# A change to a kernel

A Trainium2 kernel in raw Bass. Each change is traced through the code before it is run; then its result is given, and at the end why.

## The inputs

From the reference program:

~~~python
D_MODEL = 1024
BATCH = 1
SEQ = 512
DEPTH = 1
DEC_BATCH = 8
DEC_SEQ = 8
PAST_LEN = 4096
PAGE_SIZE = 128
N_META = 16
D_LRU = 1024
LRU_BLOCKS = 16
LRU_BW = D_LRU // LRU_BLOCKS
LRU_CONV = 4
LRU_C = 8.0
ML_HEADS = 4
D_ML = 1024
ML_DH = D_ML // ML_HEADS
MLSTM_CHUNK = 64
D_FF = 2816
FFN_CONV = 3
N_IN = D_LRU + 4 * D_ML + 2 * ML_HEADS + 2 * D_MODEL
EPS = 1e-6
kernel_name = "hawk_mlstm_parallel_gated_convffn_step"
~~~

The reference program's inputs, by name, type and shape:

~~~text
x_prompt: float32 [1, 512, 1024]
x_sample: float32 [8, 8, 1024]
state_lru_conv: float32 [1, 8, 3, 1024]
state_lru_h: float32 [1, 8, 1024]
state_mlstm_C: float32 [1, 8, 4, 256, 256]
state_mlstm_n: float32 [1, 8, 4, 256]
state_mlstm_m: float32 [1, 8, 4]
state_ffn_conv: float32 [1, 8, 2, 5632]
meta_tokens: float32 [16, 1024]
norm1_g: float32 [1, 1024]
w_in: float32 [1, 1024, 7176]
b_in: float32 [1, 7176]
lru_conv_w: float32 [1, 4, 1024]
lru_conv_b: float32 [1, 1024]
lru_w_r: float32 [1, 16, 64, 64]
lru_b_r: float32 [1, 1024]
lru_w_i: float32 [1, 16, 64, 64]
lru_b_i: float32 [1, 1024]
lru_lambda: float32 [1, 1024]
mlstm_head_g: float32 [1, 1024]
w_branch_a: float32 [1, 1024, 1024]
w_branch_b: float32 [1, 1024, 1024]
w_out: float32 [1, 1024, 1024]
norm2_g: float32 [1, 1024]
w_up: float32 [1, 1024, 5632]
ffn_conv_w: float32 [1, 3, 5632]
ffn_conv_b: float32 [1, 5632]
w_down: float32 [1, 2816, 1024]
final_g: float32 [1024]
~~~

## The kernel

This version passes the check below. Parts that the changes do not touch are left out, as marked.

~~~python
import numpy as np
import concourse.bass as bass
from concourse import mybir
from contextlib import ExitStack
F32 = mybir.dt.float32
F32R = mybir.dt.float32r
ALU = mybir.AluOpType
ACT = mybir.ActivationFunctionType
AX = mybir.AxisListType
ds = bass.ds
D = 1024
P = 128
KT = D // P
SEQ, META = 512, 16
TP = SEQ + META
NB, LS = 8, 8
T = TP + NB * LS
# ... lines 18 to 22 left out
TT = -(-T // P)
LAST = T - (TT - 1) * P
TAIL = LAST - NB * LS
NS = NB + 1
HEADS, DH = 4, 256
# ... lines 28 to 82 left out
LRU_TURN = (4, 6, 9, 11, 13, 15, 17, 19)
LRU_EXP = (5, 7, 10, 12, 14, 16, 18, 20)
LRU_ROOT = (6, 8, 12, 14, 16, 18, 21, 21)
LRU_SPLIT = (7, 9, 13, 15, 17, 19, 22, 23)
LRU_SWAP = (0, 6, 7, 9, 12, 14, 16, 18)
U0 = LW - 1
US = U0 + TP
UGR = LW - 1 + LS
UW = US + UGR * NB
UN = UW - (LW - 1)
UH = UN // 2
def proj_slot(h, n):
    return TILES["proj", h, n] % 2 if h else (T_HEAD0 + n) % 2
def main_tile(g):
    if g < 16:
        return T_U + g
    return TILES["proj", 0, g - 16] if g < 24 else T_WA + g - 24
TW = TT * P
# ... lines 101 to 115 stand in the diff
def z_of_keys(kappa):
    h, j = divmod(kappa, NKW)
    return NZ * h + (j + 1 if j < TT else TT + 4 * (j - TT + 1))
T_WB = T_NEXT
T_OUT = T_WB + 8
T_FFN = T_OUT + 8
T_FIN = T_FFN + 2 * B_HALF
FC_SET = P // 18
FC = -(-UPT // FC_SET)
TB = 4 * T
SLOT = 4 * HK * P
WS = P + 16
LINE = 256
SHIFT = 192
UP0 = FW - 1
US0 = UP0 + SEQ
UG = FW - 1 + LS
UW_F = US0 + UG * NS
CV_N = SEQ + UG * NB
# ... lines 135 to 148 left out
class Chain:
# ... lines 150 to 157 left out
    def link(self, ins):
        self(ins)
        self.wait()
    def loop(self, first, last, per, body):
        start = self.n
        with self.eng.Fori(first, last) as i:
# ... lines 164 to 166 left out
            assert self.n == per, (self.n, per)
# ... lines 168 to 174 left out
N0 = TP + PAIR
def flat(ap):
    return ap.rearrange("p o t -> p (o t)")
def hybrid_layer(nc, a, o):
    w_in, b_in = a["w_in"][0], a["b_in"][0]
    ctx = ExitStack()
    with ctx:
        base = 16512
        def sb(name, shape, off, dt=F32):
            return nc.alloc_sbuf_tensor_at(name, shape, dt, offset=base + off)
# ... lines 185 to 187 left out
        o_c = o_a + 16 * TB + LINE
        o_b = o_c + 8 * TB
        o_h = o_b + 8 * TB
        o_p = o_h + 85568
        SB_HEAD = 6 * TB + 10272 + 640
# ... lines 193 to 209 left out
        assert 4 * D * (TT - 1) <= 7 * TB
        x_tok = sb("x_tok", [P, TT, D], o_h)
        SB = SB_HEAD
# ... lines 213 to 215 left out
        assert 4 * D * TT + 128 * KT + 256 + 4 * P <= SB
        rrow = sb("rms_row", [P, T], o_h + 8 * TB)
# ... lines 218 to 220 left out
        k = head_slot("k", [P, 2, TW], 2 * TB)
        so = head_slot("sig_o", [P, 2, T], 2 * TB + 8 * TW)
        kt = head_slot("k_tok", [P, TT, DH], 4 * TB + 8 * TW)
        vt = head_slot("v_tok", [P, TT, VE], 4 * TB + 8 * TW + 5120)
        vl = [sb(f"v_lo{s}", [P, TT, VE], o_h + SB * s + 4 * TB + 8 * TW + 5120, F32R) for s in range(2)]
        assert 4 * TB + 8 * TW + 5120 + 4 * TT * VE <= SB
# ... lines 227 to 235 left out
        th = [sb("lru_tanh0", [P, UN], o_b + 6 * TB), sb("lru_tanh1", [P, UN], r + 40 * UN)]
        us = [sb("uc_swapped0", [P, UN], o_h + 2 * TB + 8 * TW), sb("uc_swapped1", [P, UN], o_h)]
# ... lines 238 to 241 left out
        qe = sb("q_e", [P, 2, T], r)
        cs = sb("c_sample", [P, 4, 2, DH], r + 2 * TB)
        cp0 = sb("c_prompt0", [P, 2, VE], r + 2 * TB + 8192)
        e1 = r + 2 * TB + 10272
        wt1 = sb("w_t1", [P, TW], e1 + TB)
        nt = sb("num_tok", [P, TT, VW], e1 + TB + 4 * TW)
        assert 2 * TB + 10272 + TB + 4 * TW + 4 * TT * VW <= 25152
        qz = sb("q_padded", [P, 2, NB, 32], r + 25152)
        vf = sb("v_feat", [P, 2, TW], r + 27200)
        ebcs = [sb("e_int0", [P, T], r + 32320), sb("e_int1", [P, T], e1)]
        assert 32320 + TB + 2 * SB <= 85568
        late = sb("c_late", [P, 2, 2, DH], o_h + 8 * TB)
        def state(h, idx):
            if idx < 4:
                return cs[:, idx]
            if idx < 6 and h + 1 == HEADS:
                return late[:, idx - 4]
            spare = hb[:, idx + 2] if idx < 6 else vf[:, idx - 6]
            return spare[:, 0:2 * DH].rearrange("p (i v) -> p i v", v=DH)
        end = [SLOT * n + 4 * (D if n < 2 else KT * WS) for n in range(6)]
        qn = sb("q_n", [P, 2, P], end[0])
        pt = sb("p_t", [P, P], end[1])
        nsq = sb("num_sq", [P, DH], end[1] + 512)
        kw = [sb(f"k_w{s}", [P, DH], end[2 + s]) for s in range(3)]
        kh = [sb(f"k_hi{s}", [P, DH], end[2 + s], F32R) for s in range(3)]
        pl = sb("p_lo", [P, P], end[1], F32R)
# ... lines 268 to 279 stand in the diff
        mh = shifted("mh", o_h + SB + LINE - 96)
        ml = shifted("ml", o_h + SB + LINE - 96 + 8 * TB)
        xsq = sb("x_sq", [P, 2, T], o_c)
        rbc = sb("rstd", [P, T], o_c + 2 * TB)
        fout = sb("f_out", [18 * FC_SET, FC, P], o_c + 3 * TB)
        gh = sb("gh", [P, HK, TD], o_h, F32R)
        gl = sb("gl", [P, HK, TD], o_h + HK * TB, F32R)
        r = o_h + 2 * HK * TB
        up = sb("up", [P, 2, UW_F], r)
        cv = sb("conv", [P, 2, CV_N + 4], r + 8 * UW_F)
        r += 8 * UW_F + 8 * (CV_N + 4)
        flast = sb("f_last", [P, UPT, 18], r)
        pr = sb("product", [P, TD], o_c + 3 * TB + 8 * D)
        whi3 = sb("whi_third", [P, HK * P], o_p - 2 * SLOT - 64, F32R)
        wlo3 = sb("wlo_third", [P, HK * P], o_p - SLOT - 64, F32R)
        assert r + 72 * UPT <= o_p - 2 * SLOT - 64
        gate_in_w = stage[:, 0, D + 296:D + 296 + 8 * KT].rearrange("p (k c) -> p k c", c=8)
        gate_z = sb("gate_z", [P, T], o_b + 7 * TB)
# ... lines 298 to 315 left out
        assert 16 * FIN + 4 * D * TT + 12 * TD <= 16 * TB + LINE
# ... lines 317 to 328 left out
        cp = [cp0, sb("c_prompt1", [P, 2, VE], r + 1312)]
# ... lines 330 to 345 left out
        hdram = nc.dram_tensor("head_rows", [DH, TW], F32, kind="Internal").ap()
        kdram, vdram = (nc.dram_tensor(n_, [TW, DH], F32, kind="Internal").ap() for n_ in ("key_rows", "value_rows"))
        mdram = nc.dram_tensor("merged_rows", [P, SPILL[2] - SPILL[0], T - M0], F32, kind="Internal").ap()
# ... lines 349 to 351 left out
        bank = ctx.enter_context(nc.psum_tensor("bank", [P, 4, 512], F32))
# ... lines 353 to 355 left out
        def Y(n):
            return bank[:, n % 2, 0:VE]
        def NU(n):
            return bank[:, n % 2, 400:432]
        ZP = bank[:, 2:4, 0:VE]
# ... lines 361 to 363 left out
        def of(z, t0=0, t1=T):
            return z[:, BEGIN + t0:BEGIN + t1]
        def of_down(z, t0, t1=T):
            return z[:, 512 - HALF_D + t0:512 - HALF_D + t1]
        def of_first(z, t0=0, t1=T):
# ... lines 369 to 417 left out
        scores, p_done = sem("scores"), sem("p_done")
# ... lines 419 to 421 left out
        qe_done, kw_done, y_done, y_evicted, z_done, z_evicted = (
            sem("qe_done"), sem("kw_done"), sem("y_done"), sem("y_evicted"), sem("z_done"),
            sem("z_evicted"))
# ... lines 425 to 427 left out
        head_hi, head_lo = sem("head_hi"), sem("head_lo")
# ... lines 429 to 459 left out
        def _(sp):
# ... lines 461 to 475 left out
            def load_tile(dst, sems, i):
# ... lines 477 to 479 left out
                elif i < TT - 1:
                    sp.dma_start(dst[:, i], xp[P * i - META:P * i - META + P]).then_inc(sems[i], 16)
                else:
                    sp.dma_start(dst[0:TAIL, i], xp[SEQ - TAIL:SEQ]).then_inc(sems[i], 16)
                    sp.dma_start(dst[TAIL:LAST, i], xs).then_inc(sems[i], 16)
            for i in range(2):
                load_tile(x_tok, x_in, i)
            load(1, 1, w_in, slice(0, P))
            load_tile(x_tok, x_in, 2)
            load(2, 0, w_in, slice(P, 2 * P))
# ... lines 490 to 497 left out
            for hf in range(2):
                lo_, hi_ = slice(BW * hf, BW * hf + BW), slice(BW - BW * hf, 2 * BW - BW * hf)
# ... lines 500 to 504 left out
            load(3, 1, w_in, slice(2 * P, 3 * P))
# ... lines 506 to 516 left out
            load(4, 0, w_in, slice(3 * P, 4 * P))
# ... lines 518 to 520 left out
            with nc.allow_non_contiguous_dma(reason="32 single values"):
                sp.dma_start(mst, a["state_mlstm_m"][0].rearrange("b h -> h b")).then_inc(gate_rows_in, 16)
            sp.wait_ge(w_lo, 3)
            load(5, 1, w_in, slice(4 * P, 5 * P))
# ... lines 525 to 528 left out
            def head_col(n):
                h, part, j = n // 8, PARTS[n % 8 // 2], n % 2
                return D * (1 + part) + DH * h + P * j
            def main_load(g):
                b = B_U + g
                sp.wait_ge(w_lo, b - 1)
                if g < 16:
                    c0 = P * g if g < 8 else COL_GA + P * (g - 8)
                    load(b, b % 2, w_in, slice(c0, c0 + P))
                elif g < 24:
                    c0 = head_col(g - 16)
                    load(b, b % 2, w_in, slice(c0, c0 + P))
                else:
                    load(b, b % 2, a["w_branch_a"][0], slice(P * (g - 24), P * (g - 24) + P))
# ... lines 543 to 572 left out
            load_tokens(0, vt[0][:, :, 0:DH], vdram, v_stored, vt_in[0])
# ... lines 574 to 578 left out
            def head_load(n):
# ... lines 580 to 585 left out
                load(b, b % 2, w_in, slice(c0, c0 + P))
            def c_load(h, idx):
                if h:
                    sp.wait_ge(c_out[idx], 16 * h)
                if h + 1 == HEADS and idx in (4, 5):
                    sp.wait_ge(z_evicted, NZ * (HEADS - 1))
                if h + 1 < HEADS and idx >= 6:
                    sp.wait_ge(kv_turned, 4 * (h + 2))
                sp.dma_start(state(h, idx), a["state_mlstm_C"][0, ORDER[idx], h].rearrange("(i p) v -> p i v", p=P)
                             ).then_inc(c_in[idx], 16)
            def c_store(h, idx):
                sp.wait_ge(z_evicted, NZ * h + TT + idx + 1)
                sp.dma_start(o["s_mlstm_C"][0, ORDER[idx], h].rearrange("(i p) v -> p i v", p=P), state(h, idx)
                             ).then_inc(c_out[idx], 16)
            def spread_load(h):
                s = h % 2
                if h >= 2:
                    sp.wait_ge(z_evicted, NZ * (h - 1))
# ... lines 604 to 611 left out
            def spill(f0, f1):
                sp.wait_ge(tile_evicted, T_WA + f1)
                sp.dma_start(mdram[:, f0 - SPILL[0]:f1 - SPILL[0]], merged[:, f0:f1, M0:]
                             ).then_inc(x_spill, 16)
            head_load(8)
            spill(SPILL[0], SPILL[1])
            head_load(9)
            spill(SPILL[1], SPILL[2])
# ... lines 620 to 624 left out
            with nc.allow_non_contiguous_dma(reason="32 single values"):
# ... lines 626 to 629 left out
            def next_load(h, j):
                if h + 1 < HEADS:
                    head_load(8 * (h + 2) + j)
                else:
                    sp.wait_ge(w_lo, B_WB + j - 1)
                    load(B_WB + j, (B_WB + j) % 2, wb, slice(P * j, P * j + P))
# ... lines 636 to 648 left out
            for h in range(HEADS):
                for n in range(2 if h else 3, 8):
                    if h and n == 3:
                        store_heads(h - 1)
                    elif h and n == 4:
# ... lines 654 to 669 left out
                sp.wait_ge(z_evicted, NZ * h + TT)
                sp.dma_start(o["p_mlstm_C"][0, 0, h].rearrange("(i p) v -> p i v", p=P), cp[h % 2][:, :, 0:DH]
                             ).then_inc(cp_out, 16)
                if h + 1 == HEADS:
                    sp.wait_ge(x_spill, 48)
                    sp.dma_start(merged[:, SPILL[0]:SPILL[2], M0:], mdram).then_inc(x_spill, 16)
# ... lines 676 to 678 left out
                if h + 1 < HEADS:
                    load_tokens(h + 1, vt[(h + 1) % 2][:, :, 0:DH], vdram, v_stored, vt_in[(h + 1) % 2])
# ... lines 681 to 689 left out
            for j in (2, 3):
                sp.wait_ge(w_lo, B_WB + j - 1)
                load(B_WB + j, (B_WB + j) % 2, wb, slice(P * j, P * j + P))
# ... lines 693 to 700 left out
            for i in range(2, 4):
                for j in range(2):
                    b = B_WB + 2 * i + j
                    sp.wait_ge(w_lo, b - 1)
                    load(b, (B_WB + j) % 2, wb, slice(256 * i + 128 * j, 256 * i + 128 * j + P))
# ... lines 706 to 775 left out
        def _(pool):
# ... lines 777 to 804 left out
            def lo(b, slot, n):
                pool.wait_ge(w_hi, b)
                pool.tensor_tensor(spaced(wlo[:, slot]), packed(stage[:, slot, 0:n]), spaced(whi[:, slot]).bitcast(F32),
                                   ALU.subtract).then_inc(w_lo, 1)
# ... lines 809 to 816 left out
            pool.tensor_tensor(spaced(wlo3), packed(stage[:, 1, 0:D]), spaced(whi3).bitcast(F32), ALU.subtract
# ... lines 818 to 832 left out
            for s in range(2):
                st(pool.memset(vl[s][:, 0:4, DH:VE].bitcast(F32), 0.0))
                st(pool.memset(vt[s][:, 4, DH:VE], 1.0))
# ... lines 836 to 842 left out
            for i in range(2 * B_HALF):
# ... lines 844 to 846 left out
                if i % B_HALF < 2 * HK:
                    pool.tensor_tensor(spaced(l_), packed(stage[:, b % 2, 0:D]), spaced(w_).bitcast(F32), ALU.subtract
                                       ).then_inc(w_lo, 1)
                else:
                    pool.tensor_tensor(l_, stage[:, b % 2, :], w_.bitcast(F32), ALU.subtract).then_inc(w_lo, 1)
        @block.scalar
        def _(act):
            st = Chain(act, act_step)
            def hi(b, slot, n, t, loaded):
# ... lines 856 to 858 left out
                act.activation(spaced(whi[:, slot]), packed(stage[:, slot, 0:n]), ACT.Copy).then_inc(w_hi, 1)
# ... lines 860 to 879 left out
            def square_tile(i):
                n = P if i < TT - 1 else LAST
# ... lines 882 to 886 left out
            def rms_of(i):
                n = P if i < TT - 1 else LAST
# ... lines 889 to 892 left out
            def scale_tile(i):
                n = P if i < TT - 1 else LAST
                act.wait_ge(rinv_done, i + 1)
                act.activation(x_scaled[i][0:n, :], x_tok[0:n, i], ACT.Copy, scale=rinv[0:n, i:i + 1]).then_inc(xs_act, 1)
            def xn_high(n):
                f, t0, t1 = job(n)
                act.wait_ge(tile_done, T_XN + (n + 1 if n >= 8 else n // 2 * 2 + 2))
                act.activation(xh[:, f, t0:t1], turned(n), ACT.Copy, scale=cols[:, C_N1 + f:C_N1 + f + 1]
                               ).then_inc(xn_hi, 1)
            def x_copy(n):
# ... lines 903 to 905 left out
                act.activation(x_raw[:, f, t0:t1], turned(n), ACT.Copy).then_inc(tile_evicted, 1)
            def columns(t, m0, m1):
                act.wait_ge(tile_done, t + 1)
                for m in range(m0, m1):
                    c0 = 0 if m else C_N2
                    ins = act.activation(cols[:, P * m + c0:P * m + ROWS[m]],
                                         wide[t % 2][:, P * (m - m0) + c0:P * (m - m0) + ROWS[m]], ACT.Copy)
# ... lines 913 to 919 left out
            act.activation(cols[:, C_N1:C_N1 + 8], ring_bank(3)[:, 0:8], ACT.Copy).then_inc(tile_evicted, 1)
# ... lines 921 to 939 left out
            act.activation(spaced(whi3), packed(stage[:, 1, 0:D]), ACT.Copy).then_inc(w_hi, 1)
# ... lines 941 to 949 left out
            act.activation(rms_rows[:, :], bank[0:TT, 0, 0:P], ACT.Copy).then_inc(rms_copied, 1)
# ... lines 951 to 973 left out
            def lru_split(p):
                act.wait_ge(lru_h, p + 1)
                st(act.activation(hh[:, p, 0:TP], uc[:, p, 0:TP], ACT.Copy))
                act.activation(hh[:, p, TP:T].rearrange("p (b l) -> p b l", l=LS),
                               uc_samples(p), ACT.Copy
# ... lines 979 to 995 left out
            def evict_u(g):
# ... lines 997 to 1000 left out
                st(act.activation(u[:, g, U0:US], of(z, 0, TP), ACT.Identity, bias=bias))
                act.wait_ge(tile_evicted, t)
                act.activation(u[:, g, US:UW].rearrange("p (b l) -> p b l", l=UGR)[:, :, LW - 1:],
                               of(z, TP).rearrange("p (b l) -> p b l", l=LS), ACT.Identity, bias=bias
# ... lines 1005 to 1011 left out
            def project(n):
# ... lines 1013 to 1015 left out
                if h == HEADS:
                    jj = n - 8 * HEADS
                    if jj == 0:
                        act.wait_ge(z_evicted, NZ * (HEADS - 1))
                    elif jj == 4:
# ... lines 1021 to 1034 left out
                elif part == 0:
# ... lines 1036 to 1047 left out
            def gate_evict():
# ... lines 1049 to 1051 left out
                act.activation(by_halves(gs[:, 1, :]), bank[32:32 + HEADS, 2:4, 0:T // 2], ACT.Copy
# ... lines 1053 to 1060 left out
            act.activation(by_halves(gate_z[:, :]), bank[:, 2:4, 0:T // 2], ACT.Copy).then_inc(gate_copied, 1)
            for g in range(RAW, 31):
# ... lines 1063 to 1070 left out
                elif g < 16:
# ... lines 1072 to 1075 left out
                elif g < 24:
                    project(g - 16)
                elif g == 24:
                    act.wait_ge(lc_done, 1)
                    st(act.activation(conv_out[:, :], bank2(0)[0:27, :], ACT.Copy))
                    act.activation(h_out[:, :], bank2(1)[0:72, 0:P], ACT.Copy).then_inc(lc_ready, 1)
            act.wait_ge(gt_done, 1)
            act.activation(guard, bank[:, 3, 0:4 * TT], ACT.Exp, scale=-1.0).then_inc(guard_ready, 1)
            spread(0)
            def squares(h, c):
                n = TT * h + c
                act.wait_ge(y_evicted, n + 1)
                if n:
                    act.wait_ge(sq_done, n)
                if h and c == 0:
                    act.wait_ge(var_done, h)
                act.activation(nsq[:, :], nt[:, c, 0:DH], ACT.Square, accum_out=nss[:, c:c + 1]).then_inc(sq_done, 1)
            def hb_split(f):
                act.activation(xh[:, f, M0:], hb[:, f, M0:], ACT.Copy).then_inc(hb_hi, 1)
            def norm_root(h):
                act.wait_ge(var_done, h + 1)
                act.activation(rtok, rtok, ACT.Sqrt).then_inc(root_done, 1)
            def value_hi(h):
                if h == 0:
                    act.wait_ge(x_spill, 48)
# ... lines 1101 to 1113 stand in the diff
            value_hi(0)
            for h in range(HEADS):
# ... lines 1116 to 1122 stand in the diff
                    project_hi(8 * (h + 1) + n)
                    if n == 7 and h + 1 < HEADS:
                        value_hi(h + 1)
                    if n == 5 and h + 1 < HEADS:
                        spread(h + 1)
                    if 1 <= n <= TT:
                        squares(h, n - 1)
                    if n == 6:
                        norm_root(h)
                    if n == 7 and h + 1 == HEADS:
                        for f in range(6):
                            act.wait_ge(x_free, f // 2 + 1)
                            act.wait_ge(head_done, f + 1)
                            hb_split(f)
                    project(8 * (h + 1) + n)
            act.wait_ge(tile_done, T_WB)
            for f in (6, 7):
                act.wait_ge(head_done, 2 * (HEADS - 1) + f - 5)
                hb_split(f)
            hi(B_WB + 1, (B_WB + 1) % 2, D, T_WB, loads_of(B_WB + 1))
            def wb_pair(i):
                for j in range(2):
# ... lines 1145 to 1149 left out
                    act.activation(flat(mh[:, ds(f, 1), M0:]), flat(merged[:, ds(f, 1), M0:]), ACT.Copy).then_inc(m_hi, 1)
            wb_pair(0)
            act.wait_ge(n_turned, 1)
            act.activation(n_rows[:, :], by[0:72, 0:P], ACT.Copy).then_inc(n_ready, 1)
# ... lines 1154 to 1156 left out
            def ffn_hi(i):
# ... lines 1158 to 1161 left out
                if i % B_HALF < 2 * HK:
                    act.activation(spaced(ffn_weight(i)[0]), packed(stage[:, b % 2, 0:D]), ACT.Copy).then_inc(w_hi, 1)
                else:
                    act.activation(ffn_weight(i)[0], stage[:, b % 2, :], ACT.Copy).then_inc(w_hi, 1)
            def out_pair(i, final=False):
                for j in range(2):
# ... lines 1168 to 1176 left out
                    act.activation(flat(xh[:, ds(f, 1), M0:]), flat(resid[:, ds(f, 1), M0:]), ACT.Copy,
# ... lines 1178 to 1187 left out
            for h in range(2):
# ... lines 1189 to 1192 left out
                def product_hi(k_):
                    act.wait_ge(prod_done, HK * h + k_ + 1)
                    act.activation(gh[:, k_], pr[:, :], ACT.Copy).then_inc(g_hi, 1)
# ... lines 1196 to 1209 left out
                else:
                    def square(m):
# ... lines 1212 to 1217 left out
                        act.activation(resid[:, m, META:], resid[:, m, META:], ACT.Copy,
# ... lines 1219 to 1227 left out
                    st(act.activation(flat(fout[:, 0:full]), bank2(0)[0:18 * FC_SET, 0:P * full], ACT.Copy))
                    st.wait()
                    act.activation(fout[0:rest, full], bank2(0)[0:rest, P * full:P * full + P], ACT.Copy
# ... lines 1231 to 1238 left out
            def part_square(m, part):
# ... lines 1240 to 1243 left out
                if m == 6:
                    act.wait_ge(fin_sq, 7 + 2 * part)
                    act.activation(resid[:, 6, t0:t1], resid[:, 6, t0:t1], ACT.Copy, scale=cols[:, C_FG + 6:C_FG + 7]
# ... lines 1247 to 1251 left out
            def scaled_rows(part):
                act.wait_ge(fin_rms, part + 1)
                for j, i in enumerate(final_tiles[part]):
                    n = P if i < TT - 1 else TD - SEQ
                    act.wait_ge(fin_turned, part * (TT - LATE) + j + 1)
                    act.activation(y[0:n, i, 6 * P:D], final(i)[0:n], ACT.Copy, scale=rmsf[0:n, i:i + 1]).then_inc(y_act, 1)
# ... lines 1258 to 1266 left out
        def _(dve):
# ... lines 1268 to 1271 left out
            def square_tile(i, count):
                n = P if i < TT - 1 else LAST
# ... lines 1274 to 1279 left out
            def invert(i):
                n = P if i < TT - 1 else LAST
                dve.wait_ge(rms_done, i + 1)
                dve.reciprocal(rinv[0:n, i:i + 1], rms[0:n, i:i + 1]).then_inc(rinv_done, 1)
            def scale_tile(i, c0, c1):
                n = P if i < TT - 1 else LAST
# ... lines 1286 to 1289 left out
            def xn_low(n):
                f, t0, t1 = job(n)
                dve.wait_ge(xn_hi, n + 1 if n >= 8 else n // 2 * 2 + 2)
                mul_add(xl[:, f, t0:t1], turned(n), cols[:, C_N1 + f:C_N1 + f + 1], xh[:, f, t0:t1].bitcast(F32),
                        ALU.mult, ALU.subtract).then_inc(xn_lo, 1)
# ... lines 1295 to 1369 left out
            sam = slice(TP, T)
# ... lines 1371 to 1383 left out
            def lru_scan(p):
# ... lines 1385 to 1393 left out
                st(cpy(hlast[:, :, p], x[:, TP - 1:UN:UGR]))
            def lru_lo(p):
# ... lines 1396 to 1398 left out
                st(tt(hl[:, p, 0:TP], x[:, 0:TP], hh[:, p, 0:TP].bitcast(F32), ALU.subtract))
                st.wait()
                st.link(tt(rest.rearrange("p (b l) -> p b l", l=LS),
                           uc_samples(p), hh[:, p, TP:T].bitcast(F32).rearrange("p (b l) -> p b l", l=LS),
                           ALU.subtract))
                cpy(hl[:, p, TP:T], rest).then_inc(lru_lo_, 1)
# ... lines 1405 to 1412 left out
            def gates_log():
                log1p_rest(yy, s3, s4, s5, LSE_MID)
                st.link(ts(yy, f_, 0.0, None, ALU.min))
                st.link(tt(f_, yy, s3, ALU.subtract))
# ... lines 1417 to 1428 left out
            def gates_rows():
                A, M, Bc = yy, s4, s3
                st(dve.memset(gq[0:96 + HEADS, TP + PAIR:TW], 0.0))
                st.link(tt(A, Bc, M, ALU.subtract))
# ... lines 1433 to 1435 left out
                st(tt(gq[32:32 + HEADS, 0:N0], ig[:, 0:N0], Bc[:, 0:N0], ALU.subtract))
                st(tt(late_pairs(gq[32:32 + HEADS, N0:TW]), grouped(ig[:, N0:T], PAIR), grouped(Bc[:, N0:T], PAIR),
                      ALU.subtract))
                st(cpy(gq[96:96 + HEADS, 0:N0], M[:, 0:N0]))
                st(cpy(late_pairs(gq[96:96 + HEADS, N0:TW]), grouped(M[:, N0:T], PAIR)))
            def gates_inter():
                A, M = yy, s4
                st(cpy(gq[64:64 + HEADS, 0:P], A[:, 0:P]))
                for c in range(1, TT):
                    e = P * c + (P if c < 4 else TAIL)
                    st(ts(gq[64:64 + HEADS, P * c:e], A[:, P * c:e], M[:, P * c - 1:P * c], None, ALU.add))
# ... lines 1447 to 1449 left out
                st(cpy(mout, M[:, TP - 1:T:LS]))
# ... lines 1451 to 1468 left out
            for g in range(3, 24):
# ... lines 1470 to 1482 left out
                elif g == 20:
                    gates_log_first()
                elif g == 22:
                    log1p_terms(s4, s5, LSE_TERMS - 1, LSE_MID)
                elif g == 23:
# ... lines 1488 to 1523 left out
            def hb_rest(f):
                dve.wait_ge(hb_hi, f + 1)
                tt(xl[:, f, M0:], hb[:, f, M0:], xh[:, f, M0:].bitcast(F32), ALU.subtract).then_inc(hb_lo, 1)
            def turn_blocks(h, src, n):
                dve.wait_ge(tile_evicted, TILES["proj", h, n] + 1)
                if n == 3:
                    dve.wait_ge(k_stored, 16 * 8 * (h + 1))
                elif h > 1:
                    dve.wait_ge(ht_stored, 16 * 8 * (h - 1))
                for j in range(2):
                    dve.transpose(turn_tmp[j], src[:, j, :]).then_inc(kv_turned, 1)
            def gated_head(h):
                dve.wait_ge(ht_in, 48 * (h + 1))
                for f in (2 * h, 2 * h + 1):
                    mul_add(hb[:, f, M0:], hb[:, f, M0:], cols[:, C_HG + f:C_HG + f + 1], so[h % 2][:, f % 2, M0:],
                            ALU.mult, ALU.mult).then_inc(head_done, 1)
            for h in range(HEADS):
                s = h % 2
                ebc, cpr = ebcs[s], cp[s]
                def queries():
                    dve.wait_ge(tile_evicted, TILES["proj", h, 5] + 1)
                    dve.wait_ge(e_done, h + 1)
                    if h == 0:
                        dve.wait_ge(qz_zero, 1)
                        st.link(dve.memset(qe[:, :, TP:T], 0.0))
                    for j in range(2):
                        tt(qe[:, j, P:TP], q[s][:, j, P:TP], ebc[:, P:TP], ALU.mult).then_inc(qe_done, 1)
                def sample_queries():
                    if h == 0:
                        st.wait()
                    for p in range(2):
                        at = PAIR + LS * p
                        tt(qz[:, :, p:NB:2, at:at + LS],
                           q[s][:, :, TP:T].rearrange("p i (j l) -> p i j l", l=PAIR)[:, :, :, LS * p:LS * p + LS],
                           ebc[:, TP:T].rearrange("p (i j l) -> p i j l", i=1, l=PAIR)[:, :, :, LS * p:LS * p + LS]
                           .to_broadcast([P, 2, NB // 2, LS]), ALU.mult).then_inc(qe_done, 1)
                    dve.wait_ge(qe_done, 6 * h + 4)
                    for p in range(2):
                        at = PAIR + LS * p
                        tt(qn[:, :, :].rearrange("p i (j l) -> p i j l", l=2 * PAIR)[:, :, :, at:at + LS],
                           qz[:, :, p:NB:2, at:at + LS],
                           nst[:, 1 + p:NS:2, 2 * h:2 * h + 2].rearrange("p j (i o) -> p i j o", o=1)
                           .to_broadcast([P, 2, NB // 2, LS]), ALU.mult).then_inc(qe_done, 1)
# ... lines 1567 to 1578 stand in the diff
                    tt(cl[:, :, :], cpr[:, :, :], ch[:, :, :].bitcast(F32), ALU.subtract).then_inc(head_lo, 1)
                for c in range(TT):
                    n, kap = TT * h + c, NZ * h + c
                    w = wt[s][:, P * c:P * c + P]
                    dve.wait_ge(scores, n + 1)
                    dve.wait_ge(w_done, n + 1)
# ... lines 1585 to 1597 stand in the diff
                        dve.wait_ge(kw_done, kappa + 1)
                        mul_add(kl[:, :], kt[s][:, c], wcol, kh[kappa % 3][:, :].bitcast(F32), ALU.mult, ALU.subtract
                                ).then_inc(head_lo, 1)
                    def prob_low():
                        dve.wait_ge(head_hi, his(h, "probs", c))
                        tt(pl[:, :], pt[:, :], ph[:, :].bitcast(F32), ALU.subtract).then_inc(head_lo, 1)
                    def update_prompt():
                        dve.wait_ge(z_done, kap + 1)
                        last_ = P * c + (P if c < 4 else TAIL) - 1
                        if c == 0:
                            if h >= 2:
                                dve.wait_ge(cp_out, 16 * (h - 1))
                            cpy(cpr[:, :, :], ZP).then_inc(z_evicted, 1)
                            return
                        dve.wait_ge(z_evicted, kap)
                        mul_add(cpr[:, :, :], cpr[:, :, :], ebc[:, last_:last_ + 1], ZP).then_inc(z_evicted, 1)
                    def update_sample(idx):
                        dve.wait_ge(z_done, kap + idx + 2)
                        C, col = state(h, idx).rearrange("p i v -> p (i v)"), TP + LS * ORDER[idx] + LS - 1
                        mul_add(C, C, ebc[:, col:col + 1], bank[:, idx % 4]).then_inc(z_evicted, 1)
                    def y_evict():
                        dve.wait_ge(y_done, n + 1)
                        cpy(nt[:, c, :], Y(n)[:, 0:VW]).then_inc(y_evicted, 1)
                    if c == 0:
                        dve.wait_ge(kt_in[s], moved(h))
                    if c < 4:
                        if c == 0:
                            value_low()
                        prob_low()
                        keys(c, w[:, P - 1:P])
                        if c == 0:
                            queries()
                        else:
                            query_low(c)
                        if c == 1:
                            sample_queries()
                        elif c == 2 and h + 1 < HEADS:
                            mask_add(h + 1)
                        elif c == 3:
                            if h + 1 < HEADS:
                                turn_blocks(h + 1, k[(h + 1) % 2], 1)
                            if h:
                                gated_head(h - 1)
# ... lines 1641 to 1647 stand in the diff
                        at = PAIR + LS * p + LS - 1
                        st.link(dve.tensor_reduce(wsum[:, p:p + 1], w[:, at:P:2 * PAIR], axis=AX.X, op=ALU.add))
                        keys(TT + p, wsum[:, p:p + 1])
                    update_prompt()
                    nall = nst[:, 1:NS, 2 * h:2 * h + 2]
                    dec = ebc[:, TP + LS - 1:T:LS].rearrange("p (b o) -> p b o", o=1)
                    st.link(tt(ntmp, nall, dec.to_broadcast([P, NB, 2]), ALU.mult))
                    dve.wait_ge(y_done, n + 1)
                    st(tt(nall.rearrange("p (j b) i -> p j b i", b=2), ntmp.rearrange("p (j b) i -> p j b i", b=2),
                          NU(n).rearrange("p (i j b) -> p j b i", i=2, j=4)[:, :, 2:4, :], ALU.add))
                    dve.wait_ge(z_evicted, kap + 1)
                    st(cpy(nst[:, 0, 2 * h:2 * h + 2], cpr[:, :, DH]))
                    st.wait()
                    y_evict()
                    den = nt[:, :, DH]
                    dve.wait_ge(guard_ready, 1)
                    dve.wait_ge(y_evicted, n + 1)
                    st.link(mul_add(ng, den, -1.0, den, ALU.mult, ALU.max))
# ... lines 1666 to 1668 left out
                    mul_add(rtok, nss, 1.0 / DH, ng, ALU.mult, ALU.add).then_inc(var_done, 1)
                    for idx in range(4):
                        update_sample(idx)
                    def scale_tokens():
                        dve.wait_ge(root_done, h + 1)
                        st.link(dve.reciprocal(rtok, rtok))
                        for i in range(TT):
                            ts(nt[:, i, 0:DH], nt[:, i, 0:DH], rtok[:, i:i + 1], None, ALU.mult).then_inc(nt_scaled, 1)
# ... lines 1677 to 1705 left out
            tt(spaced(wlo[:, b % 2]), packed(stage[:, b % 2, 0:D]), spaced(whi[:, b % 2]).bitcast(F32), ALU.subtract).then_inc(w_lo, 1)
            def wb_pair(i):
                for j in range(2):
# ... lines 1709 to 1716 left out
                    tt(flat(ml[:, ds(f, 1), M0:]), flat(m_), flat(mh[:, ds(f, 1), M0:]).bitcast(F32), ALU.subtract
# ... lines 1718 to 1733 left out
            def out_pair(i, more=True):
                for j in range(2):
# ... lines 1736 to 1741 left out
                    mul_add(flat(xl[:, ds(f, 1), M0:]), flat(r_), cols[:, ds(f + C_N2, 1)],
                            flat(xh[:, ds(f, 1), M0:]).bitcast(F32), ALU.mult, ALU.subtract).then_inc(x2_lo, 1)
# ... lines 1744 to 1762 left out
            for h in range(2):
                def evict_up(k_, j):
# ... lines 1765 to 1768 left out
                    st(tt(grouped(U[:, US0:UW_F - UG], UG)[:, :, FW - 1:], grouped(of(z, TP), LS),
                          grouped(rbc[:, TP:T], LS), ALU.mult))
                    tt(U[:, 0:US0], of(z, M0, TP), rbc[:, M0:TP], ALU.mult).then_inc(tile_evicted, 1)
# ... lines 1772 to 1776 left out
                def conv(k_, j):
                    ft = k_ + HK * h + UPT // 2 * j
                    U, c_ = up[:, j], cv[:, j, 0:CV_N]
                    w = [cols[:, C_FCW[m] + ft:C_FCW[m] + ft + 1] for m in range(FW)]
                    bias = cols[:, C_FCB + ft:C_FCB + ft + 1]
                    st.link(ts(c_, U[:, 0:CV_N], w[0], bias, ALU.mult, ALU.add))
                    st.link(mul_add(c_, U[:, 1:1 + CV_N], w[1], c_))
                    ins = mul_add(c_, U[:, 2:2 + CV_N], w[2], c_)
# ... lines 1785 to 1796 left out
                def product_lo(k_):
                    dve.wait_ge(g_hi, HK * h + k_ + 1)
                    tt(gl[:, k_], pr[:, :], gh[:, k_].bitcast(F32), ALU.subtract).then_inc(g_lo, 1)
# ... lines 1800 to 1875 left out
        def _(pe):
# ... lines 1877 to 1906 left out
            def turn(n, i):
                f, t0, t1 = job(n)
                m = P if i < TT - 1 else LAST
# ... lines 1910 to 1923 left out
            def gate_products():
                pe.wait_ge(w_lo, 4)
                pe.wait_ge(tile_evicted, T_U + 2)
                for hf in range(2):
                    for kk in range(KT):
                        j = kk % 4
                        last = pe.matmul(bank[32 * j:32 * j + 32, 2 + hf, 0:T // 2], gate_w[:, kk, :],
                                         x_raw[:, kk, T // 2 * hf:T // 2 * hf + T // 2], start=kk < 4, stop=kk >= 4,
                                         tile_position=(0, 32 * j), skip_group_check=True)
# ... lines 1933 to 1997 left out
            def lru_gates(p):
# ... lines 1999 to 2013 left out
                A, B = slice(0, BW), slice(BW, P)
                for hf in range(2):
                    c_ = slice(UH * hf, UH * hf + UH)
                    for g, k_, m_ in ((0, A, A), (0, B, B), (1, A, B), (1, B, A)):
                        x_ = us[p % 2][k_, c_] if g else uc[k_, p, c_]
                        last = pe.matmul(bank[m_, 2 * g + hf, 0:UH], bd[g][k_, p, m_], x_, start=True, stop=True,
                                         tile_position=(k_.start, m_.start), skip_group_check=True)
                last.then_inc(lru_ps, 1)
            for g in range(RAW + 1, 16):
                if g in LRU_TURN:
                    lru_gates(LRU_TURN.index(g))
                elif g == 3:
# ... lines 2026 to 2042 left out
            for n in range(8):
                if 16 + n in LRU_TURN:
                    lru_gates(LRU_TURN.index(16 + n))
                fill(0, n)
            for f in range(8):
# ... lines 2048 to 2054 left out
                elif f == 6:
# ... lines 2056 to 2062 left out
            pe.wait_ge(gt_ready, 1)
            pe.wait_ge(guard_ready, 1)
            pe.wait_ge(qz_zero, 1)
            for h in range(HEADS):
                s = h % 2
                def mix(m):
                    last = fill(h + 1, 5 + m // 4, range(2 * m % KT, 2 * m % KT + 2))
                    if h + 1 == HEADS and m in (8, 9, 10):
                        last.then_inc(x_free, 1)
                def score(c):
                    n = TT * h + c
                    if n >= 2:
                        pe.wait_ge(p_done, n - 1)
                    if h and c == 0:
                        pe.wait_ge(z_evicted, NZ * h)
                    for jj in range(2):
                        last = pe.matmul(X(n), chunk(k[s], jj, c), q[s][:, jj, P * c:P * c + P] if c < 4 else windows(q[s][:, jj, P * c:T]), start=jj == 0, stop=jj == 1,
                                         skip_group_check=True)
# ... lines 2081 to 2112 stand in the diff
                        pe.wait_ge(kw_done, kappa + 1)
                        if c:
# ... lines 2115 to 2130 stand in the diff
                            last = across(P * c, P, True)
                        last.then_inc(y_done, 1)
                        outer()
                        return
                    w = wt[s][:, P * c:TW]
                    pe.wait_ge(kt_in[s], moved(h))
                    for ii in range(2):
                        pe.matmul(NU(n)[:, 16 * ii:16 * ii + 16], kt[s][:, c, P * ii:P * ii + P], w[:, LS - 1:P:LS],
                                         start=False, stop=True, skip_group_check=True)
                    mix(0)
                    across(P * c, LAST, False)
                    outer()
                    mix(1)
                    mix(2)
                    for ii in range(2):
                        pe.matmul(Y(n)[:, DH:VW], qn[:, ii, :], ones[:, 0:1], start=False, stop=False,
                                  skip_group_check=True)
                    for idx in range(NB):
                        pe.wait_ge(c_in[idx], 16 * (h + 1))
                    for g in range(2):
                        for ii in range(2):
                            for j in range(4):
                                last = pe.matmul(Y(n)[32 * j:32 * j + 32, 0:DH], qz[:, ii, ORDER[4 * g + j], :],
                                                 state(h, 4 * g + j)[:, ii, :], start=False, stop=g == 1 and ii == 1,
                                                 tile_position=(0, 32 * j), skip_group_check=True)
                    last.then_inc(y_done, 1)
                    def outers(g):
                        kappa = NKW * h + TT + g
                        pe.wait_ge(kw_done, kappa + 1)
                        for ii in range(2):
                            for j in range(4):
                                rows_ = slice(32 * j, 32 * j + 32)
                                lz = pe.matmul(bank[:, j, DH * ii:DH * ii + DH], kw[kappa % 3][rows_, P * ii:P * ii + P],
                                               vt[s][rows_, c, 0:DH], start=True, stop=True, tile_position=(32 * j, 0),
                                               skip_group_check=True)
                                if ii:
                                    lz.then_inc(z_done, 1)
# ... lines 2168 to 2170 left out
                    pe.wait_ge(z_evicted, kap + 1)
# ... lines 2172 to 2174 left out
                    pe.wait_ge(z_evicted, kap + 5)
                    outers(1)
                    def turn_back(j):
                        pe.wait_ge(nt_scaled, TT * (h + 1))
                        pe.wait_ge(z_evicted, kap + 7 + 2 * j)
# ... lines 2180 to 2192 left out
                for c in range(TT):
                    values(c)
# ... lines 2195 to 2200 left out
            pe.wait_ge(z_evicted, NZ * HEADS)
# ... lines 2202 to 2219 left out
            def ffn_begin(n):
# ... lines 2221 to 2224 left out
                elif ffn_bank(n) < 2:
# ... lines 2226 to 2267 left out
            def sums(buf, part, start=True, stop=True):
                for j, i in enumerate(final_tiles[part]):
                    last = pe.matmul(fsum[part][:, j:j + 1], buf[:, META + P * i:META + P * i + P], ones[:, 0:1],
                                     start=start and j == 0, stop=stop, skip_group_check=True)
# ... lines 2272 to 2306 left out
_OUTS = [("y_prompt", (1, SEQ, D)), ("y_sample", (NB, LS, D)),
         ("p_lru_conv", (1, 1, 3, D)), ("p_lru_h", (1, 1, D)), ("p_mlstm_C", (1, 1, HEADS, DH, DH)),
         ("p_mlstm_n", (1, 1, HEADS, DH)), ("p_mlstm_m", (1, 1, HEADS)), ("p_ffn_conv", (1, 1, 2, 2 * FF)),
         ("s_lru_conv", (1, NB, 3, D)), ("s_lru_h", (1, NB, D)), ("s_mlstm_C", (1, NB, HEADS, DH, DH)),
         ("s_mlstm_n", (1, NB, HEADS, DH)), ("s_mlstm_m", (1, NB, HEADS)), ("s_ffn_conv", (1, NB, 2, 2 * FF))]
# ... lines 2312 to 2325 left out
~~~

## The check

Each version is built for the chip and then run in the instruction-level simulator with its race detector on. The run must end, and the outputs must be finite and agree with the reference within bounds. A version can fail by a data race, a semaphore race, a deadlock, NaN or inf, wrong values, a read of memory that it has not written, or a refusal by the build. The simulator fills memory that was never written with NaN and refuses most reads of bytes that still belong to an earlier tile. The race detector takes semaphore waits and drains, with what follows from them, as order. Queue order serves between TensorE's matmuls and transposes, except in the row-tile case below; on another engine it does not order a compute instruction's write after an earlier compute instruction's read, whatever the distance. It also counts as data races, when nothing orders them, two engines on one PSUM bank and 32-partition quadrant, reads included; two matmuls from different row tiles of one tiling mode into one bank and quadrant; and two Pool instructions in which different Q7 cores both read or both write the same 16 partitions, the cores being counted from each operand's start partition. A wait on an engine's compute instruction covers its earlier compute instructions. Most reads of SBUF or PSUM bytes last written under another tensor's name are refused, padding included.

## Change 1, to the kernel above

~~~diff
--- before.py
+++ after.py
@@ -101,15 +101,15 @@
 PAIR = 2 * LS
 VW = DH + 1
 VE = DH + 2
-SPILL = (2, 6, 7)
+SPILL = (1, 6, 7)
 def his(h, what, c=0):
     if c == 0:
-        return 11 * h + ("values", "probs").index(what) + 1
-    return 11 * h + 3 * c + ("state", "probs", "queries").index(what)
+        return 14 * h + ("values", "probs").index(what) + 1
+    return 14 * h + 3 * c + ("state", "probs", "queries").index(what)
 def lows(h, what, c=0):
     if c == 0:
-        return 15 * h + ("values", "probs", "keys").index(what) + 1
-    return 15 * h + 4 * c + ("state", "probs", "keys", "queries").index(what)
+        return 20 * h + ("values", "probs", "keys").index(what) + 1
+    return 20 * h + 4 * c + ("state", "probs", "keys", "queries", "values").index(what)
 ORDER = (0, 2, 4, 6, 1, 3, 5, 7)
 NKW, NZ = TT + 2, TT + NB
 C_SLOTS = NB
@@ -268,12 +268,13 @@
         ph = sb("p_hi", [P, P], o_h + 2 * SB, F32R)
         ql = sb("q_lo", [P, 2, T], o_h + 2 * SB, F32R)
         spill_at = o_c + SPILL[0] * TB
-        vh = sb("v_hi", [P, 4, VE], spill_at, F32R)
-        ch = sb("c_hi", [P, 2, VE], spill_at + 4128, F32R)
-        cl = sb("c_lo", [P, 2, VE], spill_at + 6208, F32R)
-        kl = sb("k_lo", [P, DH], spill_at + 8288, F32R)
-        qh = [sb(f"q_hi{n}", [P, 2, P], spill_at + 9312 + 1024 * n, F32R) for n in range(2)]
-        assert 9312 + 2048 <= (SPILL[2] - SPILL[0]) * TB
+        vh = sb("v_hi", [P, TT, VE], spill_at, F32R)
+        vl4 = sb("v_lo_last", [P, VE], spill_at + 12416, F32R)
+        ch = sb("c_hi", [P, 2, VE], spill_at + 5184, F32R)
+        cl = sb("c_lo", [P, 2, VE], spill_at + 7264, F32R)
+        kl = sb("k_lo", [P, DH], spill_at + 9344, F32R)
+        qh = [sb(f"q_hi{n}", [P, 2, P], spill_at + 10368 + 1024 * n, F32R) for n in range(2)]
+        assert 12416 + 4 * VE <= (SPILL[2] - SPILL[0]) * TB
         n_rows = sb("n_rows", [72, P], end[0] + 1024)
         mask = sb("mask", [P, 2, P], end[5])
         gbs = sb("sig_gb", [P, 8, T], o_h)
@@ -1101,13 +1102,14 @@
                 else:
                     act.wait_ge(z_done, NZ * (h - 1) + TT)
                 act.wait_ge(vt_in[h % 2], moved(h))
-                act.activation(vh[:, :, 0:DH], vt[h % 2][:, 0:4, 0:DH], ACT.Copy).then_inc(head_hi, 1)
+                act.activation(vh[:, :, 0:DH], vt[h % 2][:, :, 0:DH], ACT.Copy).then_inc(head_hi, 1)
             def prob_hi(h, c):
                 act.wait_ge(p_done, TT * h + c + 1)
                 act.activation(ph[:, :], pt[:, :], ACT.Copy).then_inc(head_hi, 1)
             def query_hi(h, c):
                 act.wait_ge(qe_done, 6 * h + 2)
-                act.activation(qh[c % 2][:, :, :], qe[:, :, P * c:P * c + P], ACT.Copy).then_inc(head_hi, 1)
+                m = P if c < 4 else LAST
+                act.activation(qh[c % 2][:, :, 0:m], qe[:, :, P * c:P * c + m], ACT.Copy).then_inc(head_hi, 1)
             def state_hi(h, c):
                 act.wait_ge(z_evicted, NZ * h + c + 1)
                 act.activation(ch[:, :, :], cp[h % 2][:, :, :], ACT.Copy).then_inc(head_hi, 1)
@@ -1116,7 +1118,7 @@
                 for n in range(8):
                     if n == 0:
                         prob_hi(h, 0)
-                    elif n < 4:
+                    elif n < TT:
                         state_hi(h, n - 1)
                         prob_hi(h, n)
                         query_hi(h, n)
@@ -1567,12 +1569,17 @@
                 def value_low():
                     if h == 0:
                         dve.wait_ge(x_spill, 48)
+                        st(dve.memset(vl4[:, DH:VE].bitcast(F32), 0.0))
                         st.link(dve.memset(vh[:, :, DH:VE].bitcast(F32), 1.0))
                     dve.wait_ge(head_hi, his(h, "values"))
-                    tt(vl[s][:, 0:4, 0:DH], vt[s][:, 0:4, 0:DH], vh[:, :, 0:DH].bitcast(F32), ALU.subtract).then_inc(head_lo, 1)
+                    tt(vl[s][:, 0:4, 0:DH], vt[s][:, 0:4, 0:DH], vh[:, 0:4, 0:DH].bitcast(F32), ALU.subtract
+                       ).then_inc(head_lo, 1)
+                def last_value_low():
+                    tt(vl4[:, 0:DH], vt[s][:, 4, 0:DH], vh[:, 4, 0:DH].bitcast(F32), ALU.subtract).then_inc(head_lo, 1)
                 def query_low(c):
                     dve.wait_ge(head_hi, his(h, "queries", c))
-                    tt(ql[:, :, P * c:P * c + P], qe[:, :, P * c:P * c + P], qh[c % 2][:, :, :].bitcast(F32), ALU.subtract
+                    m = P if c < 4 else LAST
+                    tt(ql[:, :, P * c:P * c + m], qe[:, :, P * c:P * c + m], qh[c % 2][:, :, 0:m].bitcast(F32), ALU.subtract
                        ).then_inc(head_lo, 1)
                 def state_low(c):
                     dve.wait_ge(head_hi, his(h, "state", c + 1))
@@ -1585,13 +1592,13 @@
                     if n:
                         dve.wait_ge(y_done, n)
                     tt(pt[:, :], w, X(n), ALU.mult).then_inc(p_done, 1)
-                    if 1 <= c < 4:
+                    if c:
                         state_low(c - 1)
                     def keys(j, wcol):
                         kappa = NKW * h + j
                         if kappa >= 3:
                             dve.wait_ge(z_done, z_of_keys(kappa - 3))
-                        if j >= 4:
+                        if j > 4:
                             ts(kw[kappa % 3][:, :], kt[s][:, c], wcol, None, ALU.mult).then_inc(kw_done, 1)
                             return
                         ts(kh[kappa % 3][:, :], kt[s][:, c], wcol, None, ALU.mult).then_inc(kw_done, 1)
@@ -1641,7 +1648,10 @@
                         y_evict()
                         update_prompt()
                         continue
+                    prob_low()
                     keys(c, w[:, TAIL - 1:TAIL])
+                    query_low(c)
+                    last_value_low()
                     if h + 1 < HEADS:
                         turn_blocks(h + 1, vf, 3)
                     for p in range(2):
@@ -2081,32 +2091,20 @@
                     last.then_inc(scores, 1)
                 def values(c):
                     n, kap = TT * h + c, NZ * h + c
-                    if c < 4:
-                        pe.wait_ge(head_lo, lows(h, "probs", c))
-                    else:
-                        pe.wait_ge(p_done, n + 1)
+                    pe.wait_ge(head_lo, lows(h, "probs" if c < 4 else "values", c))
+                    v_low = vl[s][:, c, :] if c < 4 else vl4[:, :]
                     if n >= 2:
                         pe.wait_ge(y_evicted, n - 1)
                     def three(z, a_hi, a_lo, b_hi, b_lo, start, stop):
                         for m, (a_, b_) in enumerate(((a_hi, b_hi), (a_hi, b_lo), (a_lo, b_hi))):
                             last = pe.matmul(z, a_, b_, start=start and m == 0, stop=stop and m == 2, skip_group_check=True)
                         return last
-                    if c < 4:
-                        last = three(Y(n), ph[:, :], pl[:, :], vh[:, c, :], vl[s][:, c, :], True, c == 0)
-                    else:
-                        last = pe.matmul(Y(n), pt[:, :], vt[s][:, c, :], start=True, stop=False, skip_group_check=True)
+                    last = three(Y(n), ph[:, :], pl[:, :], vh[:, c, :], v_low, True, c == 0)
                     def across(t0, M, done):
-                        if c < 4:
-                            pe.wait_ge(head_lo, lows(h, "queries", c))
-                            for ii in range(2):
-                                last = three(Y(n), qh[c % 2][:, ii, :], ql[:, ii, t0:t0 + M], ch[:, ii, :], cl[:, ii, :],
-                                             False, done and ii == 1)
-                            return last
-                        pe.wait_ge(qe_done, 6 * h + 6)
-                        pe.wait_ge(z_evicted, kap)
+                        pe.wait_ge(head_lo, lows(h, "queries", c))
                         for ii in range(2):
-                            last = pe.matmul(Y(n)[0:M], qe[:, ii, t0:t0 + M], cp[s][:, ii, :], start=False,
-                                             stop=done and ii == 1, skip_group_check=True)
+                            last = three(Y(n)[0:M], qh[c % 2][:, ii, 0:M], ql[:, ii, t0:t0 + M], ch[:, ii, :], cl[:, ii, :],
+                                         False, done and ii == 1)
                         return last
                     def outer():
                         kappa = NKW * h + c
@@ -2115,16 +2113,10 @@
                             pe.wait_ge(z_evicted, kap)
                         elif h:
                             pe.wait_ge(z_evicted, NZ * h)
-                        if c < 4:
-                            pe.wait_ge(head_lo, lows(h, "keys", c))
-                            for ii in range(2):
-                                c_ = slice(P * ii, P * ii + P)
-                                lz = three(ZP[:, ii], kh[kappa % 3][:, c_], kl[:, c_], vh[:, c, :], vl[s][:, c, :], True, True)
-                            lz.then_inc(z_done, 1)
-                            return
+                        pe.wait_ge(head_lo, lows(h, "keys", c))
                         for ii in range(2):
-                            lz = pe.matmul(ZP[:, ii], kw[kappa % 3][:, P * ii:P * ii + P], vt[s][:, c, :],
-                                           start=True, stop=True, skip_group_check=True)
+                            c_ = slice(P * ii, P * ii + P)
+                            lz = three(ZP[:, ii], kh[kappa % 3][:, c_], kl[:, c_], vh[:, c, :], v_low, True, True)
                         lz.then_inc(z_done, 1)
                     if c < 4:
                         if c:
~~~

### Trace

1. Hunks in order.
- Constants: `SPILL` (2,6,7) becomes (1,6,7); `his` stride 11 to 14; `lows` stride 15 to 20, new entry "values".
- Buffers: `spill_at` moves down one TB; `vh` grows to TT chunks; new `vl4`; `ch`, `cl`, `kl`, `qh` move.
- ACT: `value_hi` copies all chunks of `vt`; `query_hi` narrows to LAST at c=4; the head loop runs `state_hi`, `prob_hi`, `query_hi` also for n=4.
- DVE: memset of `vl4[:, DH:VE]`; new `last_value_low`; `query_low` narrows; `state_low(3)` at c=4; `keys(4)` takes the `kh`/`kl` path; `prob_low`, `query_low(4)`, `last_value_low` added at c=4.
- PE: chunk 4 uses `three` for `Y(n)` and `ZP`; the waits `p_done`, `qe_done >= 6h+6`, `z_evicted >= kap` of the old branches are removed.

2. Numbers. TP=528, T=592, TT=5, LAST=80, TAIL=16, TB=2368, VE=258, NKW=7, NZ=13, PAIR=16.

3. Space. The spill region is 6×2368=14208 bytes. `vh` 0..5160, `ch` 5184..7248, `cl` 7264..9328, `kl` 9344..10368, `qh` 10368..12416, `vl4` 12416..13448. All are disjoint and the assert 13448 <= 14208 holds. `mdram` and the restore use `SPILL[0]:SPILL[2]`, so they follow. `spill(1,6)` waits `tile_evicted >= T_WA+6`, which covers block 1. The total of 48 on `x_spill` is unchanged; the third DMA is left out. Whether the spill saves columns below `M0` depends on left-out lines.

4. `head_hi` count per head: values 1, probs(0) 2, then state, probs, queries for c=1..4: 3,4,5 … 12,13,14. `his(h,"state",4)`=14h+12, probs 13, queries 14. The next `value_hi` gives 15=14·1+1. The stride matches.

5. `head_lo` count, in DVE order: `value_low` 1, `prob_low` 2, keys 3; c=1: state 4, probs 5, keys 6, queries 7; c=3: 12..15; c=4: state 16, probs 17, keys 18, queries 19, values 20. `lows(h,"values",4)`=20h+16+4=20h+20. All increments come from DVE, so every wait value names one instruction.

6. Deadlock at c=4? DVE: `state_low(3)` needs `state_hi(h,3)`, which needs `z_evicted >= 13h+4`, given by `update_prompt` at c=3. `prob_low` needs `prob_hi(h,4)`, which needs `p_done >= n+1`, already issued. `keys(4)` waits `z_done >= z_of_keys(kappa-3)`=13h+2. `query_low(4)` needs `query_hi`, waiting `qe_done >= 6h+2`. ACT at n=4 precedes these with `squares(h,2)` and `project(..+3)`; the projection tiles PE defers into `mix` are 5 and up, which ACT reaches later. PE then waits 20h+20. No cycle appears in the printed lines.

7. `ch`, `cl` overwritten at c=4 after PE read them in `across` of c=3? `state_hi(h,3)` waits `z_evicted >= 13h+4`; that `update_prompt` waited `z_done >= kap+1` from `outer()` of c=3, which PE issues after `across`. Closed. `cl` follows through `head_hi`. The same chain orders the write of `qh[0]` after PE's c=2 reads and after `query_low(2)`, an earlier DVE instruction than the one waited on.

8. `ph` and `pl` at c=4. `prob_hi` waits `p_done`, whose instruction waited `y_done >= n`, so PE's c=3 reads are done. `pl` aliases `pt` (`end[1]`); `prob_low` reads and writes it in place after `head_hi` covers ACT's read. `ph` is 512 bytes at the start of `ql`; `query_low(4)` writes `ql[:,0,512:592]` at bytes 2048..2368, clear of it. The next head's `pt` write waits `y_done >= n`.

9. `kl` at kappa=7h+4. The printed wait reaches only `z_done >= 13h+2`, but PE last read `kl` in `outer()` of c=3; DVE's `update_prompt` of c=3 waited `z_done >= 13h+4` earlier in its queue. Next head: `update_prompt` of c=4 waited 13h+5. Both writes are ordered. `keys(5)`, `keys(6)` still write `kw`, as `outers` reads.

10. `vl4` and `vh[:,4]`. `vt[s][:,4]` itself is not overwritten, so `outers` still reads full values. `last_value_low` reads `vh[:,4,0:DH]`, covered by the earlier `his(h,"values")` wait. The memset of `vl4` comes before `st.link`, whose wait covers it. Its rewrite in head h+1 follows DVE's wait on `z_done >= 13h+5`. `value_hi(h+1)` waits `z_done >= 13h+5`, the `outer()` of c=4, PE's last read of `vh`, which itself followed `head_lo` 20h+20. Columns DH:VE of `vh[:,4]` are 1.0, as `vt[s][:,4,DH:VE]` was. All 128 rows of `vt[:,4]` were already read by the old matmul, so they are written.

11. Removed wait `z_evicted >= kap`: `outer()` keeps it under `if c:`, and `cp` is no longer read by PE. Nothing is lost there.

12. Removed wait `qe_done >= 6h+6`. It guarded PE's later reads of `qn` and `qz`, written in `sample_queries` at c=1. PE now waits `head_lo >= 20h+20`, a later DVE instruction, and a wait on an engine's compute instruction covers its earlier compute instructions. Covered.

13. New read: `query_hi(h,4)` reads `qe[:,:,512:592]` under the name `q_e`. Columns 512..528 come from `queries()` (`qe_done` 6h+1, 6h+2); 528..592 from the memset at h=0, an earlier DVE instruction. Written and ordered. Does the next head's `queries()` overwrite `qe` after these reads? ACT's read is covered by DVE's `his(h,"queries",4)` wait. DVE's own read in `query_low(4)` needs a wait: `st.link` on the later `tensor_reduce` covers it.

14. `ql` bytes against neighbours. `ql` spans 2·TB=4736 bytes at `o_h+2*SB`; only columns up to 512 were used before. SB=6×2368+10912=25120, so `ql` runs 50240..54976 from `o_h`. `qe` lies at `r`, with `32320+TB+2*SB <= 85568` implying r=`o_h+2*SB`. So `ql` aliases `qe` exactly, in place, and `ph` aliases `qe[:,0,0:128]`, which is unused. This reopens step 13: `query_low(4)` writes `ql[:,:,512:592]` over `qe[:,:,512:592]`, including the columns 528..592.

15. Follow it. For chunks 1..3, `queries()` rewrites `qe[:,j,P:TP]` each head, restoring the name `q_e`. Columns TP:T are written as `q_e` only by `dve.memset(qe[:, :, TP:T], 0.0)` under `if h == 0`. In head 0, `query_low(4)` stores 0−0=0 there under `q_lo`. In head 1, `queries()` stops at TP=528, and `query_hi(1,4)` on ACT reads `qe[:,:,512:592]`, whose columns 528..592 were last written under `q_lo`. The check refuses most reads of bytes last written under another tensor's name. The values would be zero and right; the name is wrong. The line defining `r` is left out; the printed assert and the in-place pattern of `pl`, `kh`, `vl` place it at `o_h+2*SB`.

16. Operands. `qh[0][:,ii,0:80]` and `ql[:,ii,512:592]` are F32R stationary operands of 80 columns into `Y(n)[0:80]`, 258 columns, within one bank. A memset through `bitcast(F32)` may register under the same tensor. Whether an F32R matmul takes M=80, the Trainium skill page on PSUM notes float32r matmuls at M=70 running, so a refusal is unlikely.

17. Weighing. Counts, space and ordering close, and head 0 should run through. The fault of step 15 is certain on every schedule given the alias: at head 1, chunk 4, `query_hi` reads `q_e` bytes owned by `q_lo`. The forecast is a refused read of bytes holding another tensor's data.

Verdict before the run: it reads memory that it has not written, or goes out of bounds (chance of passing: 10 in 100).

### Result

The version read memory that it had not written, or went out of bounds.

~~~text
RuntimeError: Attempt to read data for sbuf tensor q_e_96 (id: 53) accessed memory that's potentially conflicting with
  - q_lo_117 (line 184, 
~~~

## Trying a fix

Step 15 found it: `q_e_96` (id 53) is `qe`, and the conflicting `q_lo_117` is `ql`; the message is cut after its "line 184,". Columns 528..592 need a `q_e` write in every head, so the memset in `queries()` must leave `if h == 0:`.

~~~diff
--- before.py
+++ after.py
@@ -1548,5 +1548,5 @@
                     if h == 0:
                         dve.wait_ge(qz_zero, 1)
-                        st.link(dve.memset(qe[:, :, TP:T], 0.0))
+                    st.link(dve.memset(qe[:, :, TP:T], 0.0))
                     for j in range(2):
                         tt(qe[:, j, P:TP], q[s][:, j, P:TP], ebc[:, P:TP], ALU.mult).then_inc(qe_done, 1)
~~~

Each head now writes 528..592 as `q_e` before the `qe_done` that `query_hi` awaits. The overwrite follows the reads of `ql` in the previous head, because `update_prompt` at chunk 4 waited for `z_done`, issued after `across`. The chain gains three linked steps and no shared count moves. The remaining risk is a fault hidden so far, likely in left-out waits on `x_spill` for block 1 or in the late projections. A pass is more likely than not. Chance of passing: 72 in 100.

The patched version passed the check.

The run confirms that a per-head `q_e` write of columns 528..592 ends the refusal; the patched version was not run on a chip. The patch only quiets the check: by the code the memset writes zeros over zeros. It keeps the whole change and adds a linked DVE step in heads 1 to 3. "must leave `if h == 0:`" is too strong: a second memset under `if h:` would serve too.

## Why change 1 failed

The deciding rule is the check's: most reads of SBUF or PSUM bytes last written under another tensor's name are refused, and `query_hi`'s read of `qe` is one of them.

In the passing kernel `query_low` ran only for c=1..3, columns 128..512, which `queries()` rewrites in each head, so the single memset sufficed.

By the code, `query_low(4)` stores 0−0=0 in columns 528..592, so a chip would read the same zeros.

The trace in hindsight. The forecast was right. Steps 14 and 15 decided it. The alias rested on a left-out line defining `r`; the printed assert does not name `r`, so "implying" in step 14 claims too much, but the refusal confirms the overlap.

Step 13's "Written and ordered" held for head 0 only; steps 14 and 15 corrected it.

Steps 3 and 6 rested on left-out lines. Step 3 is wrong about what they decide: the printed `spill` copies only `merged[:, f0:f1, M0:]`, so it does not save columns below `M0`; what the left-out lines decide is whether those columns are needed later. Step 16 reads too much into the PSUM page of the Trainium skill, which names M=70 and float32r matmuls side by side, not float32r at M=70. The patched version keeps the 80-column F32R matmuls, so the build accepts them.

To carry over. When an in-place write under an aliasing name is widened to new columns, check that those columns are rewritten under the original name between that write and any later read under the original name, above all columns filled once under a first-trip condition.
